# A change to a kernel

A Trainium2 kernel in Tile. Each change is traced through the code before it is run; then its result is given, and at the end why.

## The inputs

From the reference program:

~~~python
D_MODEL = 1024
BATCH = 1
SEQ = 512
DEPTH = 1
HEAD_DIM = 64
N_META = 16
BLOCK_Q = 128
SB_HEADS = 4
SP_HEADS = 4
IDX_HEADS = 8
IDX_DIM = 32
TOPK_MAX = 256
DF_HEADS = 4
N_BUCKETS = 32
MAX_DISTANCE = 128
N_BIAS_HEADS = SP_HEADS + DF_HEADS
D_FF = 2816
CONV_WIDTH = 3
EPS = 1e-6
NEG_INF = -1e30
SB_W = SB_HEADS * HEAD_DIM
SP_W = SP_HEADS * HEAD_DIM
DF_W = DF_HEADS * 2 * HEAD_DIM
SPLITS = (SB_W, SB_W, SB_W,
          SP_W, SP_W, SP_W,
          IDX_HEADS * IDX_DIM, IDX_DIM, IDX_HEADS,
          DF_W, DF_W, DF_W,
          D_MODEL, D_MODEL, D_MODEL)
D_IN = sum(SPLITS)
kernel_name = 'hybrid_gated_sb_dsa_diff_convglu'
_first_inputs = setup_inputs
_narrow_inputs = setup_inputs
~~~

The reference program's inputs, by name, type and shape:

~~~text
x: float32 [1, 512, 1024]
meta_tokens: float32 [16, 1024]
rel_bias: float32 [32, 8]
attn_norm: float32 [1, 1024]
w_in: float32 [1, 1024, 6440]
b_gate: float32 [1, 3072]
q_norm_sp: float32 [1, 64]
k_norm_sp: float32 [1, 64]
q_norm_df: float32 [1, 64]
k_norm_df: float32 [1, 64]
lam_q1: float32 [1, 64]
lam_k1: float32 [1, 64]
lam_q2: float32 [1, 64]
lam_k2: float32 [1, 64]
subln_df: float32 [1, 128]
w_br_sb: float32 [1, 256, 1024]
w_br_sp: float32 [1, 256, 1024]
w_br_df: float32 [1, 512, 1024]
w_out: float32 [1, 1024, 1024]
ffn_norm: float32 [1, 1024]
w_up: float32 [1, 1024, 5632]
conv_w: float32 [1, 3, 2816]
conv_b: float32 [1, 2816]
w_down: float32 [1, 2816, 1024]
~~~

## The kernel

This version passes the check below. Parts that the changes do not touch are left out, as marked.

~~~python
import math
from contextlib import ExitStack
import concourse.bass as bass
from concourse import mybir
from concourse.masks import make_identity
from concourse._compat import with_exitstack
F32 = mybir.dt.float32
F32R = mybir.dt.float32r
AF = mybir.ActivationFunctionType
OP = mybir.AluOpType
PSUM = bass.MemoryType.PSUM
DRAM = bass.MemoryType.DRAM
P = 128
D = 1024
T = 528
NM = 16
Q0 = 14
TQ = T - Q0
HQ = TQ - 256
TH = T // 2
DFF = 2816
NF = DFF // P
KT = D // P
TOPK = 132
ROUNDS = (TOPK + 7) // 8
# ... lines 26 to 32 stand in the diff
NPAR = C_LAM + 4 * 64
W_IX, W_QIX, W_UNIT, W_GATE = 0, 1, 3, 27
W_BR, W_OUT, W_UP, W_DN = 51, 59, 67, 111
NCHUNK = 133
DBG = {}
def nk(i):
    return NM + P * (i + 1)
@with_exitstack
def tile_kernel(ctx: ExitStack, tc, hT, wpk, par, relb, onehot, yT):
    nc = tc.nc
    V, S, G, PE = nc.vector, nc.scalar, nc.gpsimd, nc.tensor
    def dump(name, ap):
        if name in DBG:
            nc.sync.dma_start(DBG[name], ap)
    const = ctx.enter_context(tc.tile_pool(name="const", bufs=1))
    wp = ctx.enter_context(tc.tile_pool(name="wp", bufs=2))
    dram = ctx.enter_context(tc.tile_pool(name="dram", bufs=1, space=DRAM))
    ps = ctx.enter_context(tc.tile_pool(name="ps", bufs=1, space=PSUM))
    xstack = ExitStack()
    with tc.using_default_side("right"):
        xp = xstack.enter_context(tc.tile_pool(name="xp", bufs=1))
    att = ExitStack()
    ap_ = att.enter_context(tc.tile_pool(name="att", bufs=1))
    def psd():
        return ps.tile([P, 512], F32, tag="d", bufs=3, name="psd")
# ... lines 58 to 68 stand in the diff
    def pc(c):
        return prm[:, c:c + 1]
    ident = const.tile([P, P], F32, name="ident")
    make_identity(nc, ident)
    onesd = const.tile([P, P], F32, name="onesd")
    V.memset(onesd, -0.5 / D)
    ones2 = const.tile([P, P], F32, name="ones2")
    V.memset(ones2, -0.5 / 128)
    blk = const.tile([P, P], F32, name="blk")
    V.memset(blk, 0.0)
    V.memset(blk[0:64, 0:64], -0.5 / 64)
    V.memset(blk[64:128, 64:128], -0.5 / 64)
    eps = const.tile([P, 1], F32, name="eps")
    V.memset(eps, EPS)
    one = const.tile([P, 1], F32, name="one")
    V.memset(one, 1.0)
    cmask = const.tile([P, T], F32, name="cmask")
    G.memset(cmask, 0.0)
    G.affine_select(cmask, cmask, pattern=[[-1, T]], compare_op=OP.is_ge, fill=NEG, base=400,
                    channel_multiplier=1)
    smask = const.tile([P, P], F32, name="smask")
    G.memset(smask, 0.0)
    G.affine_select(smask, smask, pattern=[[-1, P]], compare_op=OP.is_gt, fill=NEG, base=0,
                    channel_multiplier=1)
    smeta = const.tile([2, NM], F32, name="smeta")
    G.memset(smeta, 0.0)
    G.affine_select(smeta, smeta, pattern=[[-1, NM]], compare_op=OP.is_gt, fill=NEG, base=Q0,
                    channel_multiplier=1)
    gq = const.tile([P, 2], F32, name="gq")
    V.tensor_scalar(gq[:, 0:1], pc(C_QSP), 0.125, None, OP.mult)
    V.tensor_scalar(gq[:, 1:2], pc(C_QDF), 0.125, None, OP.mult)
    gsub = const.tile([P, 1], F32, name="gsub")
    V.tensor_scalar(gsub, pc(C_SUB), 1.0 - LAM_INIT, None, OP.mult)
    lam = const.tile([P, 4], F32, name="lam")
    lt = const.tile([P, 2, 64], F32, name="lt")
    V.tensor_tensor(lt[:, 0], prm[:, C_LAM:C_LAM + 64], prm[:, C_LAM + 64:C_LAM + 128], OP.mult)
    V.tensor_tensor(lt[:, 1], prm[:, C_LAM + 128:C_LAM + 192], prm[:, C_LAM + 192:C_LAM + 256], OP.mult)
    V.reduce_sum(lam[:, 0:2], lt, axis=mybir.AxisListType.X)
    S.activation(lam[:, 2:4], lam[:, 0:2], AF.Exp)
    nlam = const.tile([P, 1], F32, name="nlam")
# ... lines 109 to 118 stand in the diff
            r = wp.tile([P, 8, P], F32, tag="raw", bufs=3, name=f"wr{k}")
            nc.sync.dma_start(r, wpk[k].rearrange("p (j c) -> p j c", c=P))
            wraw[k] = r
    def prep(k):
        if k is None or k in wsp:
            return
        load(k)
        r = wraw[k]
        wh = wp.tile([P, 8, P], F32R, tag="wh", bufs=2, name=f"wh{k}")
        wl = wp.tile([P, 8, P], F32R, tag="wl", bufs=2, name=f"wl{k}")
        S.copy(wh, r)
        V.tensor_tensor(wl, r, wh, OP.subtract)
        wsp[k] = (wh, wl)
# ... lines 132 to 188 stand in the diff
    def dense(k, evac, halves=HALQ, q0=Q0):
        prep(k)
        prep(after.get(k))
        for hf, (o, n) in enumerate(halves):
            d = psd()
            s0 = q0 + o
# ... lines 195 to 204 stand in the diff
        hh = tmp(F32R)
        S.copy(hh[:96, :n], raw[:96, :n])
# ... lines 207 to 220 stand in the diff
        ql = tmp(F32R)
        def ev_qix(hf, o, n, d):
            raw = tmp()
            V.tensor_tensor(raw[:, :n], d, rs[:, Q0 + o:Q0 + o + n], OP.mult)
            S.copy(qh[:, o:o + n], raw[:, :n])
            V.tensor_tensor(ql[:, o:o + n], raw[:, :n], qh[:, o:o + n], OP.subtract)
        dense(W_QIX + g, ev_qix)
# ... lines 228 to 254 stand in the diff
                V.max(m8, work[i])
# ... lines 256 to 272 stand in the diff
            if scale is None:
                V.tensor_tensor(raw[:, o:o + n], d, rs[:, r0:r0 + n], OP.mult)
            else:
# ... lines 276 to 359 stand in the diff
            S.activation(a[:m, o:o + w], st[:m, :w], AF.Abs)
            sts.append(st)
        S.activation(a[:m, :n], a[:m, :n], AF.Exp, scale=-1.0)
# ... lines 363 to 505 stand in the diff
        def ev(hf, o, n, d):
            V.tensor_tensor(g[:, m % 4, o:o + n], d, rs[:, Q0 + o:Q0 + o + n], OP.mult)
        dense(W_GATE + 8 * br + m, ev)
        G.tensor_scalar(g[:, m % 4], g[:, m % 4], pc(C_BG + 8 * br + m), None, OP.add)
# ... lines 510 to 525 stand in the diff
                mm3(d[:, :n], [(k, (m % per) * nkt + j, j) for j in range(nkt)],
                    lambda j: ys[j][0][:, o:o + n], lambda j: ys[j][1][:, o:o + n])
                V.tensor_tensor(g[:, o:o + n], g[:, o:o + n], d[:, :n], OP.mult)
# ... lines 529 to 567 stand in the diff
    uh = ffn.tile([P, KT, TQ], F32R, name="uh")
    ul = ffn.tile([P, KT, TQ], F32R, name="ul")
    rs2 = ffn.tile([P, TQ], F32, name="rs2")
# ... lines 571 to 577 stand in the diff
        prep(k)
        prep(after.get(k))
        for o, n in HALQ:
            d = psd()
            mm3(d[:, :n], [(k, j, j) for j in range(KT)], lambda kt: mh[:, kt, o:o + n],
                lambda kt: ml[:, kt, o:o + n])
            V.tensor_tensor(hm[:, m, o:o + n], hm[:, m, o:o + n], d[:, :n], OP.add)
        g = pc(C_FN + m)
        S.activation(uh[:, m], hm[:, m], AF.Copy, scale=g)
        V.scalar_tensor_tensor(ul[:, m], hm[:, m], g, uh[:, m], OP.mult, OP.subtract)
        sq = ss if m == 0 else ft()
        S.activation(sq, hm[:, m], AF.Square)
# ... lines 590 to 599 stand in the diff
    al = fa.tile([P, NF, 512], F32R, name="al")
    def up(k, evac, halves):
        prep(k)
        prep(after.get(k))
        for o, n in halves:
            d = psd()
            mm3(d[:, :n], [(k, j, j) for j in range(KT)], lambda kt: uh[:, kt, o:o + n],
                lambda kt: ul[:, kt, o:o + n])
            evac(o, n, d[:, :n])
    for f in range(NF):
        g = ft()
        def ev_g(o, n, d):
            V.tensor_tensor(g[:, o:o + n], d, rs2[:, o:o + n], OP.mult)
        up(W_UP + 2 * f, ev_g, HALQ)
        c = ft()
        S.activation(c[:, :512], g[:, 0:512], AF.Identity, bias=pc(C_CB + f), scale=pc(C_CW + f))
        for e in (1, 2):
            V.scalar_tensor_tensor(c[:, :512], g[:, e:e + 512], pc(C_CW + NF * e + f), c[:, :512], OP.mult, OP.add)
        S.activation(c[:, :512], c[:, :512], AF.Silu)
        a = ft()
        def ev_v(o, n, d):
            V.tensor_tensor(a[:, o - 2:o - 2 + n], d, rs2[:, o:o + n], OP.mult)
        up(W_UP + 2 * f + 1, ev_v, ((2, 256), (258, 256)))
        G.tensor_tensor(a[:, :512], a[:, :512], c[:, :512], OP.mult)
        S.copy(ah[:, f], a[:, :512])
        G.tensor_tensor(al[:, f], a[:, :512], ah[:, f], OP.subtract)
    for m in range(8):
        y = ft()
        d0, d1 = psd(), psd()
        e0, e1 = m * NF, (m + 1) * NF
        chunks = sorted({e // 8 for e in range(e0, e1)})
        for c in chunks:
            k = W_DN + c
            prep(k)
            prep(after.get(k))
            es = [e for e in range(e0, e1) if e // 8 == c]
            for hf, d in enumerate((d0, d1)):
                mm3(d[:, :256], [(k, e % 8, e - e0) for e in es],
                    lambda kt: ah[:, kt, 256 * hf:256 * hf + 256],
                    lambda kt: al[:, kt, 256 * hf:256 * hf + 256],
                    start=es[0] == e0, stop=es[-1] == e1 - 1)
        for hf, d in enumerate((d0, d1)):
# ... lines 642 to 644 left out
def layout(x, meta_tokens, rel_bias, attn_norm, w_in, b_gate, q_norm_sp, k_norm_sp, q_norm_df,
# ... lines 646 to 656 left out
    kix, wix = w[:, 1792:1824], w[:, 1824:1832]
    ix = np.concatenate([kix, kix, kix, wix, np.zeros((D, 24), f)], 1)
    chunks = [tiles(ix), tiles(w[:, 1536:1792])]
    for o, n in ((0, 256), (768, 256), (1832, 512)):
        for u in range(n // P):
            for c in range(3):
                chunks.append(tiles(w[:, o + c * n + u * P:o + c * n + (u + 1) * P]))
    chunks.append(tiles(w[:, 3368:]))
    for b in (w_br_sb, w_br_sp, w_br_df):
        t = tiles(A(b)[0])
        per = 8 // t.shape[2]
        chunks.append(t.reshape(8 // per, per, P, t.shape[2], P).transpose(0, 2, 1, 3, 4))
    chunks.append(tiles(A(w_out)[0]))
    t = tiles(A(w_up)[0])
    chunks.append(np.stack([t[:NF], t[NF:]], 1).reshape(2 * NF, P, KT, P))
    t = tiles(A(w_down)[0])
    chunks.append(t.transpose(0, 2, 1, 3).reshape(NF, 8, P, P).transpose(0, 2, 1, 3))
    wpk = np.concatenate([c.reshape(-1, P, 1024) for c in chunks], 0)
    assert wpk.shape[0] == NCHUNK
    cols = lambda a: A(a).reshape(-1, P).T
    two = lambda a: np.concatenate([A(a)[0], A(a)[0]])[:, None]
    lam = np.concatenate([A(a)[0] for a in (lam_q1, lam_k1, lam_q2, lam_k2)])
    par = np.concatenate([
        cols(attn_norm), cols(ffn_norm), cols(b_gate), two(q_norm_sp), two(k_norm_sp), two(q_norm_df),
        two(k_norm_df), cols(subln_df), cols(conv_b), cols(conv_w), np.broadcast_to(lam, (P, 256))], 1)
    assert par.shape[1] == NPAR
    rel = 527 - np.arange(NREL)
    n = np.maximum(rel, 0)
    large = 16 + (np.log(np.maximum(n, 1).astype(f) / f(16)) / f(math.log(8)) * f(16)).astype(np.int32)
    bucket = np.where(n < 16, n, np.minimum(large, 31))
    bucket = np.where(rel < 0, 32, bucket)
# ... lines 688 to 693 stand in the diff
    import numpy as _np
    import concourse.bacc as _bacc
    import concourse.tile as _tile
    from concourse.bass_utils import run_bass_kernel_spmd as _run
    arrays = layout(**inputs)
    nc = _bacc.Bacc("TRN2", target_bir_lowering=False, num_devices=1)
    args = [nc.dram_tensor(n, a.shape, mybir.dt.from_np(a.dtype), kind="ExternalInput").ap()
            for n, a in arrays.items()]
    out = nc.dram_tensor("yT", (D, 512), F32, kind="ExternalOutput").ap()
    with _tile.TileContext(nc) as tc:
        tile_kernel(tc, *args, out)
    r = _run(nc, [arrays], core_ids=[0])
    return _np.ascontiguousarray(r.results[0]["yT"].T)[None]
~~~

## The check

Each version is built for the chip and then run in the instruction-level simulator with its race detector on. The run must end, and the outputs must be finite and agree with the reference within bounds. A version can fail by a data race, a semaphore race, a deadlock, NaN or inf, wrong values, a read of memory that it has not written, or a refusal by the build. The simulator fills memory that was never written with NaN and refuses most reads of bytes that still belong to an earlier tile. Tile gives a tile its slot at its first write; tiles of one tag take their slots in the order in which the code first writes them, while other ready work may be reordered; a deadlock over slots is found when the kernel is built. The race detector takes semaphore waits and drains, with what follows from them, as order. Queue order serves between TensorE's matmuls and transposes, except in the row-tile case below; on another engine it does not order a compute instruction's write after an earlier compute instruction's read, whatever the distance. It also counts as data races, when nothing orders them, two engines on one PSUM bank and 32-partition quadrant, reads included; two matmuls from different row tiles of one tiling mode into one bank and quadrant; and two Pool instructions in which different Q7 cores both read or both write the same 16 partitions, the cores being counted from each operand's start partition. A wait on an engine's compute instruction covers its earlier compute instructions. Most reads of SBUF or PSUM bytes last written under another tensor's name are refused, padding included.

## Change 1, to the kernel above

~~~diff
--- before.py
+++ after.py
@@ -26,7 +26,7 @@
 NEG = -1e30
 EPS = 1e-6
 LAM_INIT = 0.8 - 0.6 * math.exp(-0.3 * 0)
-NREL = 655
+NREL = 656
 NB = 4
 C_AN, C_FN, C_BG, C_QSP, C_KSP, C_QDF, C_KDF, C_SUB, C_CB, C_CW, C_LAM = (
     0, 8, 16, 40, 41, 42, 43, 44, 45, 67, 133)
@@ -58,11 +58,45 @@
     def pss():
         return ps.tile([P, 512], F32, tag="s", bufs=2, name="pss")
     def pst():
-        return ps.tile([P, 512], F32, tag="t", bufs=1, name="pst")
+        return ps.tile([P, 512], F32, tag="t", bufs=2, name="pst")
     def psy():
-        return ps.tile([P, 512], F32, tag="y", bufs=2, name="psy")
+        return ps.tile([P, 512], F32, tag="y", bufs=1, name="psy")
+    caps = {"tmp": 13, "qk": 8, "v": 4, "y": 8, "W": 3, "pt": 6, "ptm": 4}
+    free = dict(caps)
+    def give(tag, n=1):
+        free[tag] += n
+        assert free[tag] <= caps[tag], tag
+    def take(tag, n=1):
+        free[tag] -= n
+        assert free[tag] >= 0, tag
+    def wait(tag, n=1):
+        while free[tag] < n:
+            yield 1
+        take(tag, n)
     def tmp(dt=F32):
-        return ap_.tile([P, T], dt, tag="tmp", bufs=12, name="tmp")
+        return ap_.tile([P, T], dt, tag="tmp", bufs=caps["tmp"], name="tmp")
+    def mm(*a, **k):
+        tc.keep_in_program_order(PE.matmul(*a, **k))
+    def transpose(out, x):
+        tc.keep_in_program_order(PE.transpose(out, x, ident[:x.shape[0], :x.shape[0]]))
+    streams = []
+    now = [0]
+    def spawn(gen, delay=1):
+        streams.append([gen, now[0] + delay])
+    def tick():
+        now[0] += 1
+        for s in list(streams):
+            if s[1] <= now[0]:
+                try:
+                    s[1] = now[0] + (next(s[0]) or 1)
+                except StopIteration:
+                    streams.remove(s)
+    def until(cond):
+        n = 0
+        while not cond():
+            tick()
+            n += 1
+            assert n < 10000, (free, now)
     S.preload_act_table_set("natural_log_exp_and_others")
     prm = const.tile([P, NPAR], F32, name="prm")
     nc.sync.dma_start(prm, par)
@@ -109,10 +143,12 @@
     V.tensor_tensor(nlam, lam[:, 3:4], lam[:, 2:3], OP.subtract)
     V.tensor_scalar(nlam, nlam, -LAM_INIT, None, OP.add)
     wraw, wsp = {}, {}
-    order = (list(range(W_UNIT + 6)) + list(range(W_GATE, W_GATE + 8))
-             + list(range(W_UNIT + 6, W_UNIT + 12)) + list(range(W_GATE + 8, W_GATE + 16))
-             + list(range(W_BR, W_BR + 4)) + list(range(W_UNIT + 12, W_GATE))
-             + list(range(W_GATE + 16, W_BR)) + list(range(W_BR + 4, NCHUNK)))
+    U = lambda u: [W_UNIT + 3 * u + e for e in range(3)]
+    GT = lambda br, m: [W_GATE + 8 * br + m + e for e in range(4)]
+    order = ([W_IX, W_QIX, W_QIX + 1] + U(0) + U(1) + GT(0, 0) + U(2) + U(3) + GT(0, 4) + U(4)
+             + [W_BR, W_BR + 1] + GT(1, 0) + U(5) + GT(1, 4) + U(6) + [W_BR + 2, W_BR + 3] + U(7)
+             + GT(2, 0) + GT(2, 4) + list(range(W_BR + 4, NCHUNK)))
+    assert sorted(order) == list(range(NCHUNK))
     after = dict(zip(order, order[1:]))
     def load(k):
         if k is not None and k not in wraw:
@@ -132,57 +168,71 @@
         load(after.get(after.get(k)))
     def mm3(out, prs, xh, xl, start=True, stop=True):
         n = len(prs)
+        c = 0
         for pas in range(3):
             for e, (k, j, kt) in enumerate(prs):
                 wh, wl = wsp[k]
                 w = wl if pas == 2 else wh
                 x = xl if pas == 1 else xh
-                PE.matmul(out, w[:, j, :], x(kt), start=start and pas == 0 and e == 0,
-                          stop=stop and pas == 2 and e == n - 1)
+                mm(out, w[:, j, :], x(kt), start=start and pas == 0 and e == 0,
+                   stop=stop and pas == 2 and e == n - 1)
+                c += 1
+                if c % 8 == 0:
+                    tick()
     HALF = ((0, TH), (TH, TH))
     HALQ = ((0, HQ), (HQ, 256))
     xh = xp.tile([P, KT, T], F32R, name="xh")
     xl = xp.tile([P, KT, T], F32R, name="xl")
     rs = const.tile([P, T], F32, name="rs")
     st0, st1 = pss(), pss()
-    load(0)
+    load(W_IX)
     for kt in range(KT):
         h = tmp()
         nc.sync.dma_start(h, hT[:, kt])
         sq = tmp()
         S.activation(sq, h, AF.Square)
         for (o, n), st in zip(HALF, (st0, st1)):
-            PE.matmul(st[:, :n], onesd, sq[:, o:o + n], start=kt == 0, stop=kt == KT - 1)
+            mm(st[:, :n], onesd, sq[:, o:o + n], start=kt == 0, stop=kt == KT - 1)
         S.activation(xh[:, kt], h, AF.Copy, scale=pc(C_AN + kt))
         V.scalar_tensor_tensor(xl[:, kt], h, pc(C_AN + kt), xh[:, kt], OP.mult, OP.subtract)
-        if kt == 0:
-            prep(0)
-            load(1)
-    def rstd(dst, st, n):
-        y0 = tmp()
-        a = tmp()
+        if kt == 1:
+            prep(W_IX)
+            load(W_QIX)
+    def rstd(dst, st, y0, a):
         S.activation(dst, st, AF.Ln, bias=eps, scale=-2.0)
-        S.activation(y0[:, :n], dst, AF.Exp, scale=-0.5)
-        G.tensor_tensor(a[:, :n], y0[:, :n], y0[:, :n], OP.mult)
-        V.scalar_tensor_tensor(a[:, :n], st, -0.5 * EPS, a[:, :n], OP.add, OP.mult)
-        V.scalar_tensor_tensor(dst, a[:, :n], 1.5, y0[:, :n], OP.add, OP.mult)
+        S.activation(y0, dst, AF.Exp, scale=-0.5)
+        G.tensor_tensor(a, y0, y0, OP.mult)
+        V.scalar_tensor_tensor(a, st, -0.5 * EPS, a, OP.add, OP.mult)
+        V.scalar_tensor_tensor(dst, a, 1.5, y0, OP.add, OP.mult)
+    y0, a0 = tmp(), tmp()
     for (o, n), st in zip(HALF, (st0, st1)):
-        rstd(rs[:, o:o + n], st[:, :n], n)
-    dump("rs", rs)
-    rb = ap_.tile([33, 8 * P], F32, tag="G", bufs=4, name="rb")
-    oh = ap_.tile([33, NREL], F32, tag="v", bufs=4, name="oh")
-    G.dma_start(rb, relb)
-    G.dma_start(oh, onehot)
+        rstd(rs[:, o:o + n], st[:, :n], y0[:, o:o + n], a0[:, o:o + n])
     gd = dram.tile([8, P, NREL], F32, name="gd")
-    for h in range(8):
-        for o, n in ((0, 328), (328, 327)):
-            st = pss()
-            PE.matmul(st[:, :n], rb[:, h * P:(h + 1) * P], oh[:, o:o + n], start=True, stop=True)
-            t = tmp()
-            S.copy(t[:, :n], st[:, :n])
-            G.dma_start(gd[h, :, o:o + n], t[:, :n])
+    def bias_stream():
+        rb = ap_.tile([97, 8 * P], F32, tag="G", bufs=4, name="rb")
+        rbs = ap_.tile([97, 8 * P], F32R, tag="G", bufs=4, name="rbs")
+        yield from wait("v", 2)
+        oh = ap_.tile([97, NREL], F32, tag="v", bufs=4, name="oh")
+        ohr = ap_.tile([97, NREL], F32R, tag="v", bufs=4, name="ohr")
+        G.dma_start(rb, relb)
+        G.dma_start(oh, onehot)
+        S.copy(ohr, oh)
+        S.copy(rbs, rb)
+        V.tensor_tensor(rbs[64:97], rb[64:97], rbs[64:97], OP.subtract)
+        yield 10
+        for h in range(8):
+            for o in (0, NREL // 2):
+                st = pst()
+                mm(st[:, :NREL // 2], rbs[:, h * P:(h + 1) * P], ohr[:, o:o + NREL // 2], start=True, stop=True)
+                yield from wait("tmp")
+                t = tmp()
+                S.copy(t[:, :NREL // 2], st[:, :NREL // 2])
+                G.dma_start(gd[h, :, o:o + NREL // 2], t[:, :NREL // 2])
+                give("tmp")
+                yield 2
+        give("v", 2)
     def bias_tile(h):
-        w = ap_.tile([P, T], F32, tag="W", bufs=3, name=f"W{h}")
+        w = ap_.tile([P, T], F32, tag="W", bufs=caps["W"], name=f"W{h}")
         g = gd[h]
         G.dma_start(w, bass.AP(g.tensor, g.offset + P - 1, [[NREL - 1, P], [1, T]]))
         return w
@@ -195,10 +245,13 @@
             mm3(d[:, :n], [(k, j, j) for j in range(KT)], lambda kt: xh[:, kt, s0:s0 + n],
                 lambda kt: xl[:, kt, s0:s0 + n])
             evac(hf, o, n, d[:, :n])
-    dense_t = lambda k, evac: dense(k, evac, HALF, 0)
-    kst = ap_.tile([96, T], F32R, tag="y", bufs=10, name="kst")
-    wix = tmp()
+    def dense_t(k, evac):
+        dense(k, evac, HALF, 0)
+    take("y")
+    kst = ap_.tile([96, T], F32R, tag="y", bufs=caps["y"], name="kst")
+    wix = ap_.tile([P, T], F32, tag="tmp", bufs=caps["tmp"], name="wix")
     wcol = ap_.tile([P, NB, 8], F32, tag="wcol", bufs=1, name="wcol")
+    take("tmp", 5)
     def ev_ix(hf, o, n, d):
         raw = tmp()
         V.tensor_tensor(raw[:, :n], d, rs[:, o:o + n], OP.mult)
@@ -207,14 +260,18 @@
         S.copy(kst[0:64, o:o + n], hh[0:64, :n])
         V.tensor_tensor(kst[64:96, o:o + n], raw[64:96, :n], hh[64:96, :n], OP.subtract)
         S.copy(wix[96:104, o:o + n], raw[96:104, :n])
-    dense_t(W_IX, ev_ix)
-    for i in range(NB):
+    def wcol_stream():
+        yield 4
         t = pst()
-        c0 = NM + P * i
-        PE.matmul(t[:, :8], wix[96:104, c0:c0 + P], ident[96:104, 96:104], start=True, stop=True)
-        V.tensor_copy(wcol[:, i], t[:, :8])
+        for i in range(NB):
+            c0 = NM + P * i
+            mm(t[:, 8 * i:8 * i + 8], wix[96:104, c0:c0 + P], ident[96:104, 96:104], start=True, stop=True)
+        V.tensor_copy(wcol, t[:, :8 * NB].rearrange("p (i j) -> p i j", j=8))
     def gtile(rows, dt, name):
         return ap_.tile([rows, 4, TQ], dt, tag="G", bufs=4, name=name)
+    spawn(bias_stream())
+    dense_t(W_IX, ev_ix)
+    spawn(wcol_stream())
     qst = [gtile(96, F32R, f"qst{g}") for g in range(2)]
     for g in range(2):
         qh = tmp(F32R)
@@ -228,27 +285,31 @@
         for j in range(4):
             for r, src in ((0, qh), (32, ql), (64, qh)):
                 G.dma_start(qst[g][r:r + 32, j, :], src[32 * j:32 * j + 32, :TQ])
+    give("tmp", 5)
     work = [ap_.tile([P, nk(i) + 4], F32, tag=f"work{i}", bufs=1, name=f"work{i}") for i in range(NB)]
     negs = [w[:, :nk(i)] for i, w in enumerate(work)]
+    picked = []
     def pieces(i):
         n = nk(i)
         return ((0, n),) if n <= 512 else ((0, n // 2), (n // 2, n // 2))
-    def topk_task():
+    def topk_stream():
+        yield 6
         for i in range(NB):
             c0 = 2 + P * i
             V.memset(work[i][:, nk(i):], -2e38)
             for j in range(8):
                 for o, n in pieces(i):
                     st = pss()
-                    PE.matmul(st[:, :n], qst[j // 4][:, j % 4, c0:c0 + P], kst[:, o:o + n],
-                              start=True, stop=True)
+                    mm(st[:, :n], qst[j // 4][:, j % 4, c0:c0 + P], kst[:, o:o + n], start=True, stop=True)
+                    yield from wait("tmp")
                     r = tmp()
                     S.activation(r[:, :n], st[:, :n], AF.Relu)
                     acc = cmask[:, 384 - P * i + o:384 - P * i + o + n] if j == 0 else work[i][:, o:o + n]
                     V.scalar_tensor_tensor(work[i][:, o:o + n], r[:, :n], wcol[:, i, j:j + 1], acc,
                                            OP.mult, OP.add)
-                if j % 4 == 3:
-                    yield
+                    give("tmp")
+                    yield 1
+        give("y")
         for r in range(ROUNDS):
             for i in range(NB):
                 m8 = ap_.tile([P, 8], F32, tag="m8", bufs=8, name="m8")
@@ -256,17 +317,63 @@
                 if r == ROUNDS - 1:
                     V.memset(m8[:, TOPK - 8 * r:], -2e38)
                 V.match_replace(work[i], m8, work[i], -3e38)
-            yield
+                yield 1
+            yield 2
         for i in range(NB):
             V.tensor_scalar(negs[i], negs[i], -3e38, NEG, OP.not_equal, OP.mult)
-        yield
-    def split(raw, n, name):
-        h = ap_.tile([P, T], F32R, tag="qk", bufs=8, name=name + "h")
-        l = ap_.tile([P, T], F32R, tag="qk", bufs=8, name=name + "l")
+        picked.append(1)
+    def headnorm(raw, n, gain, mat):
+        yield from wait("tmp", 4)
+        sq, r, y0, a = tmp(), tmp(), tmp(), tmp()
+        G.tensor_tensor(sq[:, :n], raw[:, :n], raw[:, :n], OP.mult)
+        yield 4
+        for o, w in (HALQ if n == TQ else HALF):
+            st = pst()
+            mm(st[:, :w], mat, sq[:, o:o + w], start=True, stop=True)
+            rstd(r[:, o:o + w], st[:, :w], y0[:, o:o + w], a[:, o:o + w])
+            yield 2
+        V.scalar_tensor_tensor(raw[:, :n], raw[:, :n], gain, r[:, :n], OP.mult, OP.mult)
+        give("tmp", 4)
+    def qk_stream(unit, e, raw, n, gain):
+        if gain is not None:
+            yield from headnorm(raw, n, gain, blk)
+        yield from wait("qk", 2)
+        h = ap_.tile([P, T], F32R, tag="qk", bufs=caps["qk"], name="qkh")
+        l = ap_.tile([P, T], F32R, tag="qk", bufs=caps["qk"], name="qkl")
         S.copy(h[:, :n], raw[:, :n])
         G.tensor_tensor(l[:, :n], raw[:, :n], h[:, :n], OP.subtract)
-        return h, l
-    def proj_raw(k, toks, scale=None):
+        give("tmp")
+        unit[e] = (h, l)
+    def v_stream(unit, raw, paired):
+        yield from wait("v", 2)
+        w = 192 if paired else P
+        vh = ap_.tile([P, 5, w], F32R, tag="v", bufs=caps["v"], name="vh")
+        vl = ap_.tile([P, 5, w], F32R, tag="v", bufs=caps["v"], name="vl")
+        def view(t, r, b0, b1):
+            if paired:
+                x = t[0:r, b0:b1]
+                return bass.AP(t.tensor, x.offset, x.ap[:2] + ((128, 2), (1, 64)))
+            return t[0:r, b0:b1]
+        def pview(t, r, nb):
+            x = t[0:r, :nb * P]
+            return x.rearrange("p (b h c) -> p b h c", h=2, c=64) if paired else x.rearrange("p (b c) -> p b c", c=P)
+        if paired:
+            G.memset(vh[:, :, 64:128].bitcast(F32), 0.0)
+            G.memset(vl[:, :, 64:128].bitcast(F32), 0.0)
+        yield 2
+        for r, b0, b1 in ((P, 1, 5), (NM, 0, 1)):
+            t = pst()
+            for b in range(b0, b1):
+                c0 = 0 if b == 0 else NM + P * (b - 1)
+                transpose(t[:r, (b - b0) * P:(b - b0 + 1) * P], raw[:, c0:c0 + r])
+            S.copy(view(vh, r, b0, b1), pview(t, r, b1 - b0))
+            V.tensor_tensor(view(vl, r, b0, b1), pview(t, r, b1 - b0), view(vh, r, b0, b1), OP.subtract)
+            yield 2
+        give("tmp")
+        unit["v"] = (vh, vl)
+    def proj(k, toks, scale=None):
+        until(lambda: free["tmp"] >= 1)
+        take("tmp")
         raw = tmp()
         def ev(hf, o, n, d):
             r0 = Q0 + o if toks == TQ else o
@@ -276,84 +383,78 @@
                 V.scalar_tensor_tensor(raw[:, o:o + n], d, scale, rs[:, r0:r0 + n], OP.mult, OP.mult)
         (dense if toks == TQ else dense_t)(k, ev)
         return raw
-    def headnorm(raw, n, gain, mat):
-        sq = tmp()
-        G.tensor_tensor(sq[:, :n], raw[:, :n], raw[:, :n], OP.mult)
-        r = tmp()
-        for o, w in (HALQ if n == TQ else HALF):
-            st = pss()
-            PE.matmul(st[:, :w], mat, sq[:, o:o + w], start=True, stop=True)
-            rstd(r[:, o:o + w], st[:, :w], w)
-        V.scalar_tensor_tensor(raw[:, :n], raw[:, :n], gain, r[:, :n], OP.mult, OP.mult)
-    def vsplit(raw, paired):
-        w = 192 if paired else P
-        vh = ap_.tile([P, 5, w], F32R, tag="v", bufs=4, name="vh")
-        vl = ap_.tile([P, 5, w], F32R, tag="v", bufs=4, name="vl")
-        def view(t, r, b0, b1):
-            if paired:
-                return bass.AP(t.tensor, t[0:r, b0:b1].offset, t[0:r, b0:b1].ap[:2] + ((128, 2), (1, 64)))
-            return t[0:r, b0:b1]
-        def pview(t, r, nb):
-            x = t[0:r, :nb * P]
-            return x.rearrange("p (b h c) -> p b h c", h=2, c=64) if paired else x.rearrange("p (b c) -> p b c", c=P)
-        if paired:
-            G.memset(vh[:, :, 64:128].bitcast(F32), 0.0)
-            G.memset(vl[:, :, 64:128].bitcast(F32), 0.0)
-        for r, b0, b1 in ((P, 1, 5), (NM, 0, 1)):
-            t = pst()
-            for b in range(b0, b1):
-                c0 = 0 if b == 0 else NM + P * (b - 1)
-                PE.transpose(t[:r, (b - b0) * P:(b - b0 + 1) * P], raw[:, c0:c0 + r], ident)
-            S.copy(view(vh, r, b0, b1), pview(t, r, b1 - b0))
-            V.tensor_tensor(view(vl, r, b0, b1), pview(t, r, b1 - b0), view(vh, r, b0, b1), OP.subtract)
-        return vh, vl
-    def scores(out, r0, qk, c0, m, o, n, stop=True):
-        qh, ql, kh, kl = qk
+    def scores(out, r0, unit, c0, m, o, n):
+        (qh, ql), (kh, kl) = unit["q"], unit["k"]
         rr = slice(r0, r0 + 64)
         for e, (a, b) in enumerate(((qh, kh), (ql, kh), (qh, kl))):
-            PE.matmul(out, a[rr, c0:c0 + m], b[rr, o:o + n], start=e == 0, stop=e == 2)
-    def softmax_scores(r0, qk, i, bias):
-        m, c0, n = (2, 0, NM) if i < 0 else (P, 2 + P * i, nk(i))
-        s = tmp()
+            mm(out, a[rr, c0:c0 + m], b[rr, o:o + n], start=e == 0, stop=e == 2)
+    def span(i):
+        return (2, 0, NM, ((0, NM),)) if i < 0 else (P, 2 + P * i, nk(i), pieces(i))
+    def wtile(i):
+        if i < 0:
+            return ap_.tile([2, NM], F32, tag="pm", bufs=8, name="pm")
+        return tmp()
+    def taketmp(i, n):
+        if i >= 0:
+            yield from wait("tmp", n)
+    def softmax_scores(s, sm, r0, unit, i, bias):
+        m, c0, n, pcs = span(i)
         mx = ap_.tile([P, 2], F32, tag="mx", bufs=6, name="mx")
-        sm = ap_.tile([P, 1], F32, tag="sm", bufs=8, name="sm")
-        pcs = ((0, NM),) if i < 0 else pieces(i)
         for e, (o, w) in enumerate(pcs):
             st = pss()
-            scores(st[:m, :w], r0, qk, c0, m, o, w)
-            V.tensor_tensor_reduce(s[:m, o:o + w], st[:m, :w], bias(i)[:m, o:o + w], -1.0,
+            scores(st[:m, :w], r0, unit, c0, m, o, w)
+            V.tensor_tensor_reduce(s[:m, o:o + w], st[:m, :w], bias[:m, o:o + w], -1.0,
                                    3e38 if e == 0 else mx[:m, e - 1:e], OP.add, OP.min, mx[:m, e:e + 1])
-        S.activation(s[:m, :n], s[:m, :n], AF.Exp, bias=mx[:m, len(pcs) - 1:len(pcs)], scale=-1.0,
-                     accum_out=sm[:m])
-        return s, sm, m, n
-    def weights_sp(r0, qk, i, bias):
-        s, sm, m, n = softmax_scores(r0, qk, i, bias)
-        r = ap_.tile([P, 1], F32, tag="sm", bufs=8, name="r")
-        V.reciprocal(r[:m], sm[:m])
-        V.tensor_scalar(s[:m, :n], s[:m, :n], r[:m], None, OP.mult)
+        S.activation(s[:m, :n], s[:m, :n], AF.Exp, bias=mx[:m, len(pcs) - 1:len(pcs)], scale=-1.0, accum_out=sm)
+    def weights_sp(unit, e, i):
+        m, c0, n, pcs = span(i)
+        wt = unit["W"][e]
+        yield from taketmp(i, 2)
+        s = wtile(i)
+        if i < 0:
+            b = wt[:, 400 - Q0:400 - Q0 + NM]
+        else:
+            b = tmp()
+            G.tensor_tensor(b[:, :n], wt[:, 384 - P * i:384 - P * i + n], negs[i], OP.add)
+            yield 2
+        r = ap_.tile([P, 2], F32, tag="r2", bufs=6, name="r2")
+        softmax_scores(s, r[:m, 0:1], 64 * e, unit, i, b)
+        V.reciprocal(r[:m, 1:2], r[:m, 0:1])
+        V.tensor_scalar(s[:m, :n], s[:m, :n], r[:m, 1:2], None, OP.mult)
+        if i >= 0:
+            give("tmp")
+        yield 1 if i < 0 else 2
         return s
-    def weights_df(qk, i, bias):
-        s1, sm1, m, n = softmax_scores(0, qk, i, bias)
-        s2, sm2, m, n = softmax_scores(64, qk, i, bias)
-        r = ap_.tile([P, 2], F32, tag="r2", bufs=4, name="r2")
-        V.reciprocal(r[:m, 0:1], sm1[:m])
-        V.reciprocal(r[:m, 1:2], sm2[:m])
-        V.tensor_tensor(r[:m, 1:2], r[:m, 1:2], nlam[:m], OP.mult)
-        G.tensor_scalar(s2[:m, :n], s2[:m, :n], r[:m, 1:2], None, OP.mult)
-        V.scalar_tensor_tensor(s1[:m, :n], s1[:m, :n], r[:m, 0:1], s2[:m, :n], OP.mult, OP.add)
+    def weights_df(unit, e, i):
+        m, c0, n, pcs = span(i)
+        wt = unit["W"][0]
+        b = wt[:, 400 - Q0:400 - Q0 + NM] if i < 0 else wt[:, 384 - P * i:384 - P * i + n]
+        yield from taketmp(i, 2)
+        s1, s2 = wtile(i), wtile(i)
+        r = ap_.tile([P, 4], F32, tag="r4", bufs=6, name="r4")
+        softmax_scores(s1, r[:m, 0:1], 0, unit, i, b)
+        yield 1 if i < 0 else 2
+        softmax_scores(s2, r[:m, 1:2], 64, unit, i, b)
+        V.reciprocal(r[:m, 2:4], r[:m, 0:2])
+        V.tensor_tensor(r[:m, 3:4], r[:m, 3:4], nlam[:m], OP.mult)
+        G.tensor_scalar(s2[:m, :n], s2[:m, :n], r[:m, 3:4], None, OP.mult)
+        V.scalar_tensor_tensor(s1[:m, :n], s1[:m, :n], r[:m, 2:3], s2[:m, :n], OP.mult, OP.add)
+        if i >= 0:
+            give("tmp")
+        yield 1 if i < 0 else 2
         return s1
     def rev(ap):
         pat = [tuple(x) for x in ap.ap]
         st, n = pat[-1]
         return bass.AP(ap.tensor, ap.offset + (n - 1) * st, pat[:-1] + [(-st, n)])
-    def weights_sb(r0, qk, i):
-        m, c0, n = (2, 0, NM) if i < 0 else (P, 2 + P * i, nk(i))
-        pcs = ((0, NM),) if i < 0 else pieces(i)
+    def weights_sb(unit, e, i):
+        m, c0, n, pcs = span(i)
+        yield from taketmp(i, 2)
+        a, c = wtile(i), wtile(i)
         sts = []
-        a = tmp()
         for o, w in pcs:
             st = pss()
-            scores(st[:m, :w], r0, qk, c0, m, o, w)
+            scores(st[:m, :w], 64 * e, unit, c0, m, o, w)
             if o + w == n:
                 dg = st[:m, w - NM:w] if i < 0 else st[:, w - P:w]
                 V.tensor_tensor(dg, dg, smeta if i < 0 else smask, OP.add)
@@ -363,143 +464,146 @@
         S.activation(a[:m, :n], a[:m, :n], AF.Ln, bias=one[:m])
         for (o, w), st in zip(pcs, sts):
             V.scalar_tensor_tensor(a[:m, o:o + w], st[:m, :w], 0.0, a[:m, o:o + w], OP.max, OP.add)
-        c = tmp()
         V.tensor_tensor_scan(rev(c[:m, :n]), one[:m].to_broadcast([m, n]), rev(a[:m, :n]), 0.0, OP.mult, OP.add)
         for (o, w), st in zip(pcs, sts):
             V.tensor_tensor(c[:m, o:o + w], st[:m, :w], c[:m, o:o + w], OP.subtract)
         S.activation(c[:m, :n], c[:m, :n], AF.Exp)
+        if i >= 0:
+            give("tmp")
+        yield 1 if i < 0 else 4
         return c
-    def pt_tile(rows, w, name):
-        if rows == NM:
-            return ap_.tile([NM, HQ], F32R, tag="ptm", bufs=4, name=name)
-        return ap_.tile([P, 512], F32R, tag="pt", bufs=6, name=name)
-    def transposed(ws, hf):
-        out = {}
-        def evac(t, rows, w):
-            th, tl = pt_tile(rows, w, "pth"), pt_tile(rows, w, "ptl")
-            S.copy(th[:, :w], t[:rows, :w])
-            V.tensor_tensor(tl[:, :w], t[:rows, :w], th[:, :w], OP.subtract)
-            return th, tl
-        def group(parts):
+    BLOCKS = ((-1, 0, 1), (2, 3))
+    GROUPS = (([(0, (0, 1)), (1, (1,))],),
+              ([(0, (2, 3)), (1, (2, 3))], [(2, (2, 3)), (3, (3,))]))
+    jobs = []
+    def weight_stream(unit, fn, heads):
+        while not ("q" in unit and "k" in unit):
+            yield 1
+        yield 4
+        for hf in range(2):
+            for e in range(heads):
+                ws = {}
+                for i in BLOCKS[hf]:
+                    ws[i] = yield from fn(unit, e, i)
+                jobs.append((unit, hf, e, heads, ws, now[0] + 4))
+        give("qk", 4)
+        for w in unit.get("W", ()):
+            give("W")
+        unit["weighted"] = True
+    def value_stream():
+        while True:
+            while not jobs:
+                yield 1
+            unit, hf, e, heads, ws, t0 = jobs.pop(0)
+            while now[0] < t0 or "v" not in unit:
+                yield 1
+            vh, vl = unit["v"]
+            tr = []
+            def evac(t, rows, w):
+                if rows == NM:
+                    th, tl = (ap_.tile([NM, HQ], F32R, tag="ptm", bufs=caps["ptm"], name="ptm") for _ in range(2))
+                else:
+                    th, tl = (ap_.tile([P, 512], F32R, tag="pt", bufs=caps["pt"], name="pt") for _ in range(2))
+                S.copy(th[:, :w], t[:rows, :w])
+                V.tensor_tensor(tl[:, :w], t[:rows, :w], th[:, :w], OP.subtract)
+                return th, tl
+            yield from wait("ptm", 2)
             t = pst()
             o = 0
-            where = []
-            for b, qs in parts:
-                where.append((b, o, qs))
-                for i in qs:
-                    PE.transpose(t[:, o:o + P], ws[i][:, NM + P * b:NM + P * (b + 1)], ident)
-                    o += P
-            th, tl = evac(t, P, o)
-            for b, o, qs in where:
-                w = P * len(qs)
-                out[b] = (th[:, o:o + w], tl[:, o:o + w], HALQ[hf][1] - w, w)
-        t = pst()
-        o = 0
-        for i in ((-1, 0, 1), (2, 3))[hf]:
-            m = 2 if i < 0 else P
-            PE.transpose(t[:NM, o:o + m], ws[i][:m, :NM], ident[:m, :m])
-            o += m
-        th, tl = evac(t, NM, o)
-        out[-1] = (th[:, :o], tl[:, :o], 0, o)
-        if hf == 0:
-            group([(0, (0, 1)), (1, (1,))])
-        else:
-            group([(0, (2, 3)), (1, (2, 3))])
-            group([(2, (2, 3)), (3, (3,))])
-        return out
-    def attend(y, tr, vh, vl, c, start, stop):
-        for e, b in enumerate(sorted(tr)):
-            th, tl, o, w = tr[b]
-            r = NM if b < 0 else P
-            for f, (v, t) in enumerate(((vh, th), (vl, th), (vh, tl))):
-                PE.matmul(y[:, o:o + w], v[:r, b + 1, c:c + P], t, start=start and e == 0 and f == 0,
-                          stop=stop and e == len(tr) - 1 and f == 2)
-    def ysplit(name):
-        return (ap_.tile([P, TQ], F32R, tag="y", bufs=10, name=name + "h"),
-                ap_.tile([P, TQ], F32R, tag="y", bufs=10, name=name + "l"))
-    def pair_task(kind, u, qk, v, out):
-        bms = {}
-        yh, yl = out
-        heads = []
-        if kind == "sp":
-            wt = [bias_tile(2 * u + e) for e in range(2)]
-        for hf in range(2):
-            y = psy()
-            for e in range(2):
-                ws = {}
-                for i in ((-1, 0, 1), (2, 3))[hf]:
-                    if kind == "sb":
-                        ws[i] = weights_sb(64 * e, qk, i)
-                    else:
-                        def bias(i, e=e):
-                            if i < 0:
-                                return wt[e][:, 400 - Q0:400 - Q0 + NM]
-                            return bm
-                        if i >= 0:
-                            bm = tmp()
-                            G.tensor_tensor(bm[:, :nk(i)], wt[e][:, 384 - P * i:384 - P * i + nk(i)], negs[i], OP.add)
-                        ws[i] = weights_sp(64 * e, qk, i, bias)
-                    yield
-                tr = transposed(ws, hf)
-                attend(y, tr, *v, 64 * e, e == 0, e == 1)
-                yield
-            o, w = HALQ[hf]
-            S.copy(yh[:, o:o + w], y[:, :w])
-            V.tensor_tensor(yl[:, o:o + w], y[:, :w], yh[:, o:o + w], OP.subtract)
-    def df_task(h, qk, v, out):
-        wt = bias_tile(4 + h)
-        def bias(i):
-            return wt[:, 400 - Q0:] if i < 0 else wt[:, 384 - P * i:]
-        yr = tmp()
-        for hf in range(2):
-            ws = {}
-            for i in ((-1, 0, 1), (2, 3))[hf]:
-                ws[i] = weights_df(qk, i, bias)
-                yield
-            tr = transposed(ws, hf)
-            y = psy()
-            attend(y, tr, *v, 0, True, True)
-            o, w = HALQ[hf]
-            S.copy(yr[:, o:o + w], y[:, :w])
-            yield
-        headnorm(yr, TQ, gsub, ones2)
-        yh, yl = out
+            for i in BLOCKS[hf]:
+                m = 2 if i < 0 else P
+                transpose(t[:NM, o:o + m], ws[i][:m, :NM])
+                o += m
+            th, tl = evac(t, NM, o)
+            tr.append((-1, th[:, :o], tl[:, :o], 0, o))
+            yield 1
+            npt = 2 * len(GROUPS[hf])
+            for parts in GROUPS[hf]:
+                yield from wait("pt", 2)
+                t = pst()
+                o = 0
+                where = []
+                for b, qs in parts:
+                    where.append((b, o, P * len(qs)))
+                    for i in qs:
+                        transpose(t[:, o:o + P], ws[i][:, NM + P * b:NM + P * (b + 1)])
+                        o += P
+                th, tl = evac(t, P, o)
+                for b, o, w in where:
+                    tr.append((b, th[:, o:o + w], tl[:, o:o + w], HALQ[hf][1] - w, w))
+                yield 2
+            give("tmp", 2)
+            yield 2
+            if e == 0:
+                y = psy()
+            for n, (b, th, tl, o, w) in enumerate(tr):
+                r = NM if b < 0 else P
+                for f, (v, t) in enumerate(((vh, th), (vl, th), (vh, tl))):
+                    mm(y[:, o:o + w], v[:r, b + 1, 64 * e:64 * e + P], t, start=e == 0 and n == 0 and f == 0,
+                       stop=e == heads - 1 and n == len(tr) - 1 and f == 2)
+                if n % 2:
+                    yield 1
+            give("pt", npt)
+            give("ptm", 2)
+            if e == heads - 1:
+                o, w = HALQ[hf]
+                if hf == 0:
+                    yield from wait("y", 2)
+                    unit["y"] = tuple(ap_.tile([P, TQ], F32R, tag="y", bufs=caps["y"], name="y") for _ in range(2))
+                    if heads == 1:
+                        yield from wait("tmp")
+                        unit["yr"] = tmp()
+                yh, yl = unit["y"]
+                if heads == 2:
+                    S.copy(yh[:, o:o + w], y[:, :w])
+                    V.tensor_tensor(yl[:, o:o + w], y[:, :w], yh[:, o:o + w], OP.subtract)
+                    if hf:
+                        unit["done"] = True
+                else:
+                    S.copy(unit["yr"][:, o:o + w], y[:, :w])
+                    if hf:
+                        spawn(subln_stream(unit))
+                if hf:
+                    give("v", 2)
+            yield 1
+    def subln_stream(unit):
+        yr = unit["yr"]
+        yield from headnorm(yr, TQ, gsub, ones2)
+        yh, yl = unit["y"]
         S.copy(yh, yr[:, :TQ])
         G.tensor_tensor(yl, yr[:, :TQ], yh, OP.subtract)
-        yield
-    tasks = []
-    def pump(n):
-        while n and tasks:
-            try:
-                next(tasks[0])
-                n -= 1
-            except StopIteration:
-                tasks.pop(0)
-    y_sb = [ysplit(f"ysb{u}") for u in range(2)]
-    bg = topk_task()
-    def slot(n=2, b=1):
-        for _ in range(b):
-            next(bg, None)
-        pump(n)
+        give("tmp")
+        unit["done"] = True
+    units = []
+    def after_unit(prev, gen):
+        while prev is not None and "weighted" not in prev:
+            yield 1
+        yield from gen
     def unit(kind, u):
         base = W_UNIT + 3 * {"sb": 0, "sp": 2, "df": 4}[kind] + 3 * u
-        slot()
-        q = proj_raw(base, TQ, 0.125 if kind == "sb" else None)
-        if kind != "sb":
-            headnorm(q, TQ, gq[:, 0:1] if kind == "sp" else gq[:, 1:2], blk)
-        qh, ql = split(q, TQ, "q")
-        slot()
-        kk = proj_raw(base + 1, T)
-        if kind != "sb":
-            headnorm(kk, T, pc(C_KSP) if kind == "sp" else pc(C_KDF), blk)
-        kh, kl = split(kk, T, "k")
-        slot()
-        vv = proj_raw(base + 2, T)
-        v = vsplit(vv, kind != "df")
-        return (qh, ql, kh, kl), v
+        me = {}
+        gains = {"sb": (None, None), "sp": (gq[:, 0:1], pc(C_KSP)), "df": (gq[:, 1:2], pc(C_KDF))}[kind]
+        q = proj(base, TQ, 0.125 if kind == "sb" else None)
+        spawn(qk_stream(me, "q", q, TQ, gains[0]))
+        kk = proj(base + 1, T)
+        spawn(qk_stream(me, "k", kk, T, gains[1]))
+        vv = proj(base + 2, T)
+        spawn(v_stream(me, vv, kind != "df"))
+        def run():
+            if kind == "sp":
+                while not picked:
+                    yield 1
+                yield from wait("W", 2)
+                me["W"] = [bias_tile(2 * u + e) for e in range(2)]
+            if kind == "df":
+                yield from wait("W", 1)
+                me["W"] = [bias_tile(4 + u)]
+            fn = {"sb": weights_sb, "sp": weights_sp, "df": weights_df}[kind]
+            yield from weight_stream(me, fn, 1 if kind == "df" else 2)
+        spawn(after_unit(units[-1] if units else None, run()))
+        units.append(me)
     gates = {}
     def gate(br, m):
-        slot()
         if m % 4 == 0:
             gates[br, m // 4] = gtile(P, F32, f"G{br}{m // 4}")
         g = gates[br, m // 4]
@@ -510,16 +614,16 @@
         if m % 4 == 3:
             S.activation(g, g, AF.Sigmoid)
             tc.keep_in_program_order(S.preload_act_table_set("natural_log_exp_and_others"))
-    def branch(br, ys):
+    def branch(br, us):
+        until(lambda: all("done" in u for u in us))
+        ys = [u["y"] for u in us]
         nkt = len(ys)
         per = 8 // nkt
         base = W_BR + (0, 2, 4)[br]
         for m in range(8):
             k = base + m // per
-            if m % per == 0:
-                slot()
-                prep(k)
-                prep(after.get(k))
+            prep(k)
+            prep(after.get(k))
             g = gates[br, m // 4][:, m % 4]
             for o, n in HALQ:
                 d = psd()
@@ -529,39 +633,37 @@
             if br:
                 a = gates[0, m // 4][:, m % 4]
                 G.tensor_tensor(a, a, g, OP.add)
-    for u in range(2):
-        qk, v = unit("sb", u)
-        tasks.append(pair_task("sb", u, qk, v, y_sb[u]))
-    for m in range(8):
+        give("y", 2 * len(us))
+    spawn(topk_stream())
+    spawn(value_stream())
+    unit("sb", 0)
+    unit("sb", 1)
+    for m in range(4):
         gate(0, m)
-    y_sp = [ysplit(f"ysp{u}") for u in range(2)]
-    for u in range(2):
-        qk, v = unit("sp", u)
-        if u == 0:
-            for _ in bg:
-                pass
-        tasks.append(pair_task("sp", u, qk, v, y_sp[u]))
-    pump(1000)
-    for m in range(8):
+    unit("sp", 0)
+    unit("sp", 1)
+    for m in range(4, 8):
+        gate(0, m)
+    unit("df", 0)
+    branch(0, units[0:2])
+    for m in range(4):
         gate(1, m)
-    branch(0, y_sb)
-    branch(1, y_sp)
-    y_df = []
-    for h in range(4):
-        qk, v = unit("df", h)
-        y_df.append(ysplit(f"ydf{h}"))
-        tasks.append(df_task(h, qk, v, y_df[h]))
+    unit("df", 1)
+    for m in range(4, 8):
+        gate(1, m)
+    unit("df", 2)
+    branch(1, units[2:4])
+    unit("df", 3)
     for m in range(8):
         gate(2, m)
-    pump(1000)
-    branch(2, y_df)
+    branch(2, units[4:8])
     mh = xp.tile([P, KT, TQ], F32R, tag="xh", name="mh")
     ml = xp.tile([P, KT, TQ], F32R, tag="xl", name="ml")
     for m in range(8):
         a = gates[0, m // 4][:, m % 4]
         S.copy(mh[:, m], a)
         V.tensor_tensor(ml[:, m], a, mh[:, m], OP.subtract)
-    dump("y_sb0", y_sb[0][0])
+    streams.clear()
     att.close()
     ffn = ctx.enter_context(tc.tile_pool(name="ffn", bufs=1))
     hm = ffn.tile([P, KT, TQ], F32, name="hm")
@@ -571,7 +673,6 @@
     ss = ffn.tile([P, TQ], F32, name="ss")
     def ft(dt=F32):
         return ffn.tile([P, TQ], dt, tag="ft", bufs=10, name="ft")
-    tmp = ft
     for m in range(8):
         nc.sync.dma_start(hm[:, m], hT[:, m, Q0:])
         k = W_OUT + m
@@ -590,10 +691,14 @@
         if m:
             G.tensor_tensor(ss, ss, sq, OP.add)
     xstack.close()
-    for o, n in HALQ:
-        st = pss()
-        PE.matmul(st[:, :n], onesd, ss[:, o:o + n], start=True, stop=True)
-        rstd(rs2[:, o:o + n], st[:, :n], n)
+    def ffn_norm():
+        yield 5
+        y0, a = ft(), ft()
+        for o, n in HALQ:
+            st = pst()
+            mm(st[:, :n], onesd, ss[:, o:o + n], start=True, stop=True)
+            rstd(rs2[:, o:o + n], st[:, :n], y0[:, o:o + n], a[:, o:o + n])
+    spawn(ffn_norm())
     with tc.using_default_side("right"):
         fa = ctx.enter_context(tc.tile_pool(name="fa", bufs=1))
     ah = fa.tile([P, NF, 512], F32R, name="ah")
@@ -688,6 +793,8 @@
     onehot = (np.arange(33)[:, None] == bucket[None]).astype(f)
     rb = np.concatenate([A(rel_bias), np.full((1, 8), NEG, f)], 0)
     relb = np.repeat(rb[:, :, None], P, 2).reshape(33, 8 * P)
+    twice = lambda a: np.concatenate([a, np.zeros((31,) + a.shape[1:], f), a], 0)
+    relb, onehot = twice(relb), twice(onehot)
     c = np.ascontiguousarray
     return {"hT": hT, "wpk": c(wpk), "par": c(par), "relb": c(relb), "onehot": c(onehot)}
 def kernel(**inputs):
~~~

### Trace

1. The hunks in order.
 - `NREL` becomes 656.
 - PSUM tags: "t" 1→2 banks, "y" 2→1, "d" 3 and "s" 2 stay. New `caps`/`free` counters, `mm`, `transpose`, and a cooperative scheduler (`spawn`, `tick`, `until`). "tmp" goes 12→13.
 - Weight `order` is rewritten.
 - `mm3` ticks every 8 matmuls; `rstd` takes its scratch from the caller.
 - Bias table: `relb`/`onehot` become 97 rows, split into F32R hi/lo, in `bias_stream`.
 - `kst`/`wix`/`wcol`: "y" 10→8 slots, one PSUM bank for four wcol products.
 - Topk, head norm, q/k/v splits, weights and values become generators.
 - `unit`, `gate`, `branch` and the main sequence are reordered.
 - FFN: the loop that wrote `rs2` becomes `ffn_norm()`, spawned. `layout`: `twice`.

2. PSUM banks: d 3 + s 2 + t 2 + y 1 = 8 of 8, each 512 fp32 = 2 KiB. It fits. In SBUF "tmp" grows by 2112 bytes and "y" shrinks by 4224; the growth is negative before the small tiles (pm, r4).

3. Bias table. `twice` gives 33 + 31 + 33 = 97 rows, the second copy at partition 64. `S.copy(rbs, rb)` rounds, then `V.tensor_tensor(rbs[64:97], rb[64:97], rbs[64:97], OP.subtract)` leaves the residue; both SBUF inputs start in the same quadrant. hi·onehot + lo·onehot restores the value. Each half is 328 columns, inside a bank. `bias_tile` reads 127 + 655p + t: in a 656 row that is column 127 − p + t, from 0 to 654. In bounds.

4. `wcol_stream`: four matmuls with `start=True` share one bank. Does a later start destroy earlier columns? The Trainium skill's PSUM page says `first_mm` clears bits over the zero region and not data, and nothing accumulates here. The row tile is 96 every time. Then one `V.tensor_copy` of 32 columns. Closed.

5. Weight order against main. `order`: IX, QIX×2, U0, U1, GT(0,0), U2, U3, GT(0,4), U4, BR 0–1, GT(1,0), U5, GT(1,4), U6, BR 2–3, U7, GT(2,·), rest. Main: sb0, sb1, gate 0–3, sp0, sp1, gate 4–7, df0, branch 0 (`per` = 4, two chunks), gates, df1, gates, df2, branch 1, df3, gates, branch 2 (`per` = 2, four chunks). They agree, so two "wh" slots hold k and its successor.

6. Ticks in the opening. A `dense` is two halves of 24 matmuls, 3 ticks each, 6 in all. From `spawn(bias_stream())` at 0: IX ends at 6, QIX at 18, sb0 at 36, sb1 at 54. `bias_stream` starts at 1, resumes at 11, makes 16 trips of 2 ticks and ends at 43. Tag "G" has 4 slots: rb, rbs, qst0, qst1. The fifth, G00, is written from 54 on, after the last bias matmul has been emitted. Topk scoring runs 25 to 64 (8+8+8+16 pieces), so qst frees before G10.

7. Could "s" deadlock? `topk_stream` holds `st` across `yield from wait("tmp")`, and `weights_sb` with i = 3 holds two "s" tiles. It needs "tmp" exhausted while topk scores. sb0: weights start at 41; i = 3 falls at 63. Held then: at most sb0's outstanding weights (about 5) and transient raws, out of 13. The v raw of sb1 goes back near 61. `wait` therefore does not yield, and `st` is evacuated in the same step. Closed on this count.

8. Slot counters elsewhere. "v": bias 2 + sb0 2 = 4; sb1 takes 2 at 55, after the return at 43. "y": kst 1, then sb 4 + sp 4 = 8 after kst is given back; df0 waits for branch 0, which main reaches without it. "pt": hf 1 takes 4 of 6. "W": sp0 2, sp1 only after sp0's give. "y" PSUM is held by `value_stream` alone, evacuated before the next job's `psy()`. "qk": sb0 and sb1 fill 8, sp0 waits for the sb0 give. No cycle appears.

9. Attention weights. `weights_df` puts both sums into one `r` tile, takes `V.reciprocal(r[:m, 2:4], r[:m, 0:2])`, and multiplies column 3 by `nlam`. Each column is written before it is read.

10. FFN norm. Before: `rs2` was written inline before `up`. Now
 `def ffn_norm(): yield 5 ... rstd(rs2[:, o:o + n], ...)` and `spawn(ffn_norm())`.
 Who writes `rs2` before the first read? Let now = N at the spawn; `streams` was cleared earlier, and the entry is due at N+1. Between there and the f loop only `fa`, `ah` and `al` are made, with no tick.

11. First trip, f = 0: `up(W_UP, ev_g, HALQ)`. First half (o = 0, n = 258): `mm3` has 8 pairs × 3 passes = 24 matmuls, so c = 8, 16, 24 tick to N+1, N+2, N+3. At N+1 `next` runs the generator up to `yield 5`, and `s[1] = now[0] + 5` = N+6. At N+2 and N+3 it is not due. `mm3` returns and `evac(o, n, d[:, :n])` emits `V.tensor_tensor(g[:, 0:258], d, rs2[:, 0:258], OP.mult)`.

12. Is the write emitted by then? No: the generator resumes at N+6, the third tick of the second half's `mm3`. So the code reads `rs2[:, 0:258]` before any instruction has written `rs2`. Could Tile's dependencies mend that? They follow the traced order: the read comes first, so the later `rstd` would be ordered after it as a write after a read, not before it. Does another line fill `rs2`? It is a fresh `ffn.tile([P, TQ], F32, name="rs2")`, its only printed writer is `rstd(rs2...)`, and the lines around the spawn are all in the diff. The second half's evac, after N+6, is in order; only the first half of f = 0 is wrong.

13. Weighing. Steps 2 to 9 close. Step 12 holds on every schedule, because it is fixed by Python tick counts. The read meets either a tile without a slot, or bytes of the "ffn" pool never written or left by the closed attention pool. The forecast is therefore a refused read of unwritten memory; NaN on the way or a refusal by the build are the neighbouring forms.

Verdict before the run: it reads memory that it has not written, or goes out of bounds (chance of passing: 4 in 100).

### Result

The version read memory that it had not written, or went out of bounds.

~~~text
RuntimeError: Attempt to read data for sbuf tensor rs2_6766 (id: 884) accessed memory that's potentially conflicting with
  - G00_1160 (line 271, id: 173)
~~~

## Trying a fix

Step 12 found this: the refused read of `rs2_6766` is the first-half evacuation of f = 0, and `G00_1160` is the attention tile whose bytes `rs2` inherits. A repair must emit `rstd` before that evacuation; shortening `yield 5` does so and keeps `ffn_norm` spawned.

~~~diff
--- before.py
+++ after.py
@@ -693,5 +693,5 @@
     xstack.close()
     def ffn_norm():
-        yield 5
+        yield 2
         y0, a = ft(), ft()
         for o, n in HALQ:
~~~

The generator starts at N+1 and now resumes at N+3, the tick after matmul 24 and still inside the first `mm3`. Both halves of `rs2` are therefore written in the code before `evac` reads them. The two "t" banks and ten "ft" slots suffice, and no space is added. The remaining risk is a race or a wrong value from the rewritten attention part that the refused read hid; the trace closed the points checked there. Chance of passing: 87 in 100.

The patched version passed the check.

The pass confirms that `rs2` is written in the code before its first read, and shows no second fault; the patched version was not run on a chip. The patch cures the fault. It gives up three ticks of the deferral, so the norm's two matmuls are emitted right after the first half's 24, no longer inside the second half. Calling the norm inline before the f loop would also mend it (not run).

## Why change 1 failed

The rule is that most reads of SBUF or PSUM bytes last written under another tensor's name are refused, as this one was; it comes from the stated check. Before the change, the inline `rstd` loop wrote `rs2` before `up` was even defined. A chip would be harmed too: the code emits the read first, so 258 columns of `g` would be scaled by leftover data (not run).

The trace in hindsight. Steps 10 to 12 decided it, and their tick counts hold on a recount. Also recounted: 24 matmuls and 3 ticks per half, `bias_stream` ending at 43, topk scoring from 25 to 64, sb0's i = 3 at 63, bias columns 0 to 654.

Step 7 rested partly on an estimate, "about 5" outstanding weights, and step 8 checked the counters only briefly. The patched version leaves those streams as they are, so its pass settles that neither deadlocks in this build. Step 13 named both never-written bytes and bytes of the closed pool; the message settles the second, `G00`.

To carry over. When inline work is moved into a generator advanced by ticks, count the ticks from its spawn to the first instruction that reads its output, and confirm that the writing instruction is emitted before that read.
